# A change to a kernel

A Trainium2 kernel in raw Bass. Each change is traced through the code before it is run; then its result is given, and at the end why.

## The inputs

From the reference program:

~~~python
D_MODEL = 1024
BATCH = 1
SEQ = 256
DEPTH = 1
RET_HEADS = 8
RET_HEAD_DIM = 64
RET_WIDTH = RET_HEADS * RET_HEAD_DIM
RET_CHUNK = 128
MLA_HEADS = 8
MLA_NOPE_DIM = 64
MLA_ROPE_DIM = 32
MLA_V_DIM = 64
MLA_Q_RANK = 256
MLA_KV_RANK = 128
MLA_WIDTH = MLA_HEADS * MLA_V_DIM
MIX_WIDTH = RET_WIDTH + MLA_WIDTH
IN_WIDTH = 4 * RET_WIDTH + MLA_Q_RANK + MLA_KV_RANK + MLA_ROPE_DIM
D_FF = 2816
CONV_WIDTH = 3
Q_BLOCK = 128
ROPE_BASE = 10000.0
EPS = 1e-6
DEPTH_2 = 2
GRID_W = 64
CTX_LEN = 256
LN_EPS = 1e-5
HEAD_DIM = 64
N_HEADS_A = D_MODEL // (2 * HEAD_DIM)
V_DIM = 2 * HEAD_DIM
QK_W = N_HEADS_A * 2 * HEAD_DIM
V_W = N_HEADS_A * V_DIM
ATTN_OUT = V_W
ATTN_SCALE = HEAD_DIM ** -0.5
ROPE_AXIS_PAIRS = HEAD_DIM // 4
CHUNK = 128
SGU_GROUPS = 4
SGU_W = D_MODEL // 2
SGU_GC = SGU_W // SGU_GROUPS
AB_IN = 2 * QK_W + V_W + 2 * SGU_W
AB_OUT = ATTN_OUT + SGU_W
AB_SPLITS = [QK_W, 2 * QK_W, 2 * QK_W + V_W, 2 * QK_W + V_W + SGU_W]
POOL_WINDOWS = (2, 4, 8, 16)
P_HEADS = 8
def setup_inputs(seed=0):
    out = dict(first_inputs(seed))
    for name, value in second_inputs(seed + 1).items():
        if name != "x":
            out[name + "_2"] = value
    return out
def setup_inputs(seed=0):
    import zlib
    import numpy as np
    out = dict(_drawn_inputs(seed))
    spreads = {}
    factors = {'ret_gn_w': 21.324,
     'mla_q_norm_w': 8.0,
     'mla_kv_norm_w': 7.782,
     'ffn_norm_w': 3.328,
     'conv_b': 14.672,
     'ada_b_2': 2.952,
     'diff_lam_2': 5.43,
     'diff_norm_g_2': 21.4,
     'sgu_ln_g_2': 23.136,
     'sgu_ln_b_2': 47.829,
     'sgu_b_2': 7.76,
     'pool_scale_2': 4.804}
    for name, (base, spread) in spreads.items():
        noise = np.random.default_rng([zlib.crc32(name.encode()), seed]).standard_normal(out[name].shape)
        drawn = base * np.exp(spread * noise) if base else spread * noise
        out[name] = __import__('jax').numpy.asarray(drawn.astype(out[name].dtype))
    for name, factor in factors.items():
        out[name] = (out[name] * factor).astype(out[name].dtype)
    return out
~~~

## The kernel

This version passes the check below. Parts that the changes do not touch are left out, as marked.

~~~python
import math
import numpy as np
import concourse.bass as bass
from concourse import mybir
F32 = mybir.dt.float32
F32R = mybir.dt.float32r
F16 = mybir.dt.float16
U32 = mybir.dt.uint32
I32 = mybir.dt.int32
ALU = mybir.AluOpType
ACT = mybir.ActivationFunctionType
AX = mybir.AxisListType.X
# ... lines 13 to 28 left out
    at = 0
# ... lines 30 to 36 left out
T_IN, T_UQ, T_UKV, T_WO, T_UP, T_DN, T_AB, T_ABO = 0, 8, 10, 23, 31, 75, 97, 129
T_PEER = (141, 431)
T_PIN, T_PG, T_PO, T_END = 413, 421, 423, 703
STAGE = ([(T_IN, "in"), (T_UQ, "lat"), (T_UKV + 1, "in"), (T_WO, "wo"), (T_UP, "up"), (T_DN, "dn"), (T_AB, "ab"), (T_ABO, "abo"),
# ... lines 41 to 52 left out
AB_STEP = {(3 + s // 4, s % 4): s for s in range(11)}
AB_STEP.update({(6 + s // 4, s % 4): 11 + s for s in range(8)})
AB_TURN = {(1, 3): ("KTc", 0), (2, 0): ("KT", 0), (2, 2): ("QT", 0), (5, 2): ("KTc", 1), (5, 3): ("KT", 1),
           (6, 0): ("QT", 1)}
ABO_TILE = (0, 1, 4, 5, 2, 3)
def ab_step(s):
    first, s = 8 * (s // 11), s % 11
    return tuple(first + s - lag if lag <= s < lag + 8 else None for lag in (0, 1, 2, 3))
class Line:
    def __init__(self, sem):
        self.sem, self.n, self.when, self.strict = sem, 0, {}, False
    def mark(self, *events, by=1):
        self.n += by
        for e in events:
            self.when[e] = self.n
        return self.sem, by
    def at(self, event):
        return self.sem, self.when[event] if self.strict else self.when.get(event, 1)
# ... lines 71 to 79 left out
ADA_FRONT, ADA_LAST = 5, 11
def ada_plan():
# ... lines 82 to 97 left out
    for i, slot in enumerate(folds):
        put("fold", i, *slot)
# ... lines 100 to 115 left out
class Plan:
    def __init__(self, nc, A, out):
# ... lines 118 to 139 left out
        self.psum = nc.alloc_psum_tensor("psum", [128, 8, 512], F32)
        self.ps = [self.psum[:, i, :] for i in range(8)]
# ... lines 142 to 186 left out
        self.slb = a("slb", 35584, [128, 512])
        self.swt = a("swt", 36096, [128, 4, 128])
        self.lamr = a("lamr", 14336, [128, 384])
        self.QT = a("QT", 2048, [128, 8, 256])
        self.KT = a("KT", 4096, [128, 8, 512])
# ... lines 192 to 198 stand in the diff
        self.keys = a("keys", 16384, [128, 2048])
        self.cand = a("cand", 18432, [128, 2048])
        self.qT = a("qT", 20480, [128, 16, 256])
        self.sc = a("sc", 24576, [128, 2, 16, 128])
        self.eq = a("eq", 28672, [128, 2048], F16)
# ... lines 204 to 224 left out
        for key, at in (("abo", 30720), ("peer0", 2048), ("pool", 13312), ("peer1", 2048)):
# ... lines 226 to 239 left out
        self.nm, self.rz, self.hs, self.hr = s(32), s(64), s(16), s(16)
# ... lines 241 to 252 left out
        self.ada_pe = self.line("ada_pe")
# ... lines 254 to 272 left out
    def stage(self, name):
        return self.line(f"{name}_pe"), self.line(f"{name}_act"), self.line(f"{name}_dve")
# ... lines 275 to 282 left out
    def ada(self, i):
        return (self.aring, self.acc, self.abr, self.row) if i < ADA_FRONT else (
# ... lines 285 to 338 left out
def pe_fold(q, P, slot):
    for kind, i in ADA_PLAN.get(slot, []):
        if kind != "fold":
# ... lines 342 to 350 left out
        elif i in (9, 10):
# ... lines 352 to 354 left out
        if ADA_TASK[i][1] in (2, 5):
            for n in range(2):
                q.matmul(banks[n][:, :], P.ones[:, :], acc[:, ada_half(i), n * 512:(n + 1) * 512], start=True,
                         stop=True).then_inc(*P.ada_pe.mark(("gate", i, n), ("fold", i)))
        else:
            for z in range(2 if ada_two(i) else 1):
# ... lines 361 to 365 left out
                t.then_inc(*P.ada_pe.mark(("cols", i, z), ("fold", i)))
def fold_out(P, i):
    return (P.ada_act if ADA_TASK[i][1] in (2, 5) else P.ada_dve).at(("fold", i))
# ... lines 369 to 484 left out
def pe_mla_step(q, P, s):
# ... lines 486 to 488 left out
    n, nt, nv = heads(s, 0, 2, 4)
# ... lines 490 to 497 left out
    if nt is not None:
        b = P.ps[nt % 2 if nt < 6 else 4 + nt % 2]
        q.wait_ge(*act.at(("x", nt)))
        if nt == 0:
            q.wait_ge(*iact.at(("ev", 2, 0)))
        elif nt < 6:
            q.wait_ge(*(iact.at(("qkT", (nt + 1) // 2)) if nt % 2 else act.at(("pT", nt - 2))))
        for j in range(3):
            t = q.transpose(b[:, j * 128:(j + 1) * 128], P.esb[:, nt % 3, j * 128:(j + 1) * 128], P.ident[:, :])
        t.then_inc(*pe.mark(("turn", nt)))
    if nv is not None:
# ... lines 509 to 512 left out
        q.wait_ge(*act.at(("pT", nv)))
        q.matmul(P.ps[6][:, c], v[:, 0:128], P.mv[:, 0, c], start=True, stop=True)
        q.matmul(P.ps[7][:, c], v[:, 128:256], P.mv[:, 0, c], start=True, stop=False)
        q.matmul(P.ps[7][:, c], v[:, 256:384], P.mv[:, 1, c], start=False, stop=True).then_inc(*pe.mark(("o", nv)))
# ... lines 517 to 532 left out
def pe_ret_step(q, P, s):
    iact = P.stage("in")[1]
    pe, act, dve = P.stage("ret")
    n, nv = heads(s, 0, 2)
# ... lines 537 to 547 left out
    if nv is not None:
        b = P.ps[2 + nv // 4]
        o = [b[:, tb * 256 + nv % 4 * 64:tb * 256 + nv % 4 * 64 + 64] for tb in range(2)]
        v = [P.P5[:, tb, 1024 + nv * 64:1088 + nv * 64] for tb in range(2)]
        m = P.rT[:, nv % 2, :]
        if nv == 0:
            q.wait_ge(*iact.at(("ev", 3, 1)))
        q.wait_ge(*dve.at(("mask", nv)))
        q.matmul(o[0], m[:, 0:128], v[0], start=True, stop=True)
        q.matmul(o[1], m[:, 128:256], v[0], start=True, stop=False)
        q.matmul(o[1], m[:, 256:384], v[1], start=False, stop=True).then_inc(*pe.mark(("o", nv)))
def pe_mla_out(q, P):
    mdve = P.stage("mla")[2]
    pe = P.stage("wo")[0]
    for g in (2, 3):
# ... lines 563 to 568 left out
        t.then_inc(*pe.mark(("turn", g)))
def pe_turns(q, P, pe, banks, src, first, slot=None):
    for tb in range(2):
        if tb and slot:
            pe_fold(q, P, slot)
        for k in range(8):
# ... lines 575 to 581 left out
            if tb and k % 2:
                t.then_inc(*pe.mark(("turn", k // 2)))
SPLIT_LAST = [(c, p, (0, 1)) for c in range(2) for p in range(4 if c == 0 else 1)] + [
    (1, p, (tb,)) for tb in range(2) for p in range(1, 4)]
def pe_wo(q, P):
# ... lines 587 to 589 left out
    for j, halves in [(j, (0, 1)) for j in range(6)] + [(j, (tb,)) for tb in range(2) for j in (6, 7)]:
# ... lines 591 to 595 left out
        for ks in range(2):
            k = 2 * p + ks
# ... lines 598 to 600 left out
            for tb in halves:
                if k == 4:
                    q.wait_ge(*(rdve.at(("mask", 6 + tb)) if c else iact.at(("ev", 4, tb))))
                t = mm3(q, P.ps[(0, 4)[c] + tb][:, :], cut(x, lambda v: v[:, tb * 128:(tb + 1) * 128]),
                        cut(sl, lambda v: v[:, ks * 512:(ks + 1) * 512]), k == 4, k == 3)
                if ks == 1:
                    t.then_inc(*pe.mark(("k", c, k, tb), *([("used", n)] if tb else [])))
def pe_ret_out(q, P):
    rdve = P.stage("ret")[2]
    pe = P.stage("wo")[0]
    for g in range(2):
# ... lines 612 to 616 left out
        t.then_inc(*pe.mark(("turn", g)))
def pe_up(q, P):
# ... lines 619 to 623 left out
    for f in range(22):
        b = P.ps[f % 4]
        for part in range(2):
            n = T_UP + 2 * f + part
            sl = pe_take(q, P, n)
            if part == 0:
                if f >= 4:
                    q.wait_ge(*dve.at(("conv", f - 4)))
                elif f < 2:
# ... lines 633 to 658 left out
def pe_ab(q, P):
    dpe, dact, ddve = P.stage("dn")
    pe, act, dve = P.stage("ab")
    pe_turns(q, P, pe, (4, 5, 6, 7),
             lambda k, tb: (P.xr[:, tb, k * 128:(k + 1) * 128], (ddve if k // 4 else dact).at(("xn", tb, k // 4))),
             (ddve.at(("x2", 0, 0)), ddve.at(("x2", 0, 1)), ddve.at(("x2", 1, 0)), fold_out(P, 2)), ("dn_end",))
    for i, c in enumerate(AB_CHUNK):
        ctx = 2 <= c < 6
        for p in range(4):
            n = T_AB + 4 * i + p
            sl = pe_take(q, P, n)
            for ks in range(2):
                k = 2 * p + ks
                for z in range(2 if ctx else 1):
                    if i == 0:
                        q.wait_ge(*(ddve.at(("cR", k)) if z else dve.at(("lo", k))))
                    for tb in range(2):
                        if k == 0:
                            q.wait_ge(*ab_bank(P, i, z, tb))
                        t = mm3(q, P.ps[AB_BANK[i][z][tb]][:, :],
                                cut(both(P.cR if z else P.hT), lambda v: v[:, k, tb * 128:(tb + 1) * 128]),
                                cut(sl, lambda v: v[:, ks * 512:(ks + 1) * 512]), k == 0, k == 7)
                        end = ks == 1 and tb == 1 and z == (1 if ctx else 0)
                        if k == 7 or end:
                            t.then_inc(*pe.mark(("c", i, z, tb, k), *([("used", n)] if end else [])))
            if (i, p) in AB_TURN:
                pe_diff_turn(q, P, *AB_TURN[i, p])
            if (i, p) in AB_STEP:
                pe_diff_step(q, P, AB_STEP[i, p])
# ... lines 688 to 695 left out
def pe_diff_turn(q, P, name, hf):
    bact, bdve = P.stage("ab")[1:]
    pe, act, dve = P.stage("da")
    src = {"KTc": P.KC, "KT": P.K, "QT": P.Q}[name]
    for g in (2 * hf, 2 * hf + 1):
        if name == "QT":
            q.wait_ge(*dve.at(("KTc", g)))
        elif hf == 0:
            q.wait_ge(*bact.at(("turn", 2 * g + (1 if name == "KTc" else 5))))
        elif name == "KTc":
# ... lines 706 to 708 left out
        for kk in (2 * g, 2 * g + 1):
            for tb in range(2):
                q.wait_ge(*bdve.at(("evz", 3 * hf, tb) if name == "KTc" else ("rope", name, tb, hf)))
                o = kk % 2 * 256 + tb * 128
                t = q.transpose(P.ps[(6 if name == "KT" else 4) + g % 2][:, o:o + 128],
                                src[:, tb, kk * 128:(kk + 1) * 128], P.ident[:, :])
        t.then_inc(*pe.mark((name, g)))
def pe_diff_step(q, P, s):
    bact, bdve = P.stage("ab")[1:]
    pe, act, dve = P.stage("da")
# ... lines 719 to 728 stand in the diff
            q.matmul(P.ps[4 + m][:, :], P.QT[64 * m:64 * m + 64, h, tb * 128:(tb + 1) * 128],
                     P.KT[64 * m:64 * m + 64, h, :], start=True, stop=True).then_inc(*pe.mark(("s", n, m)))
    if nt is not None:
        q.wait_ge(*dve.at(("mixed", nt)))
        if nt % 8:
            q.wait_ge(*act.at(("eT", nt - 1)))
        for j in range(4):
            t = q.transpose(P.ps[6][:, j * 128:(j + 1) * 128], P.ex(nt, 0)[:, j * 128:(j + 1) * 128], P.ident[:, :])
        t.then_inc(*pe.mark(("turn", nt)))
    if nv is not None:
        q.wait_ge(*act.at(("eT", nv)))
        if nv % 8:
            q.wait_ge(*dve.at(("ao", nv - 1)))
        else:
            for tb in range(2):
                q.wait_ge(*bact.at(("ev", 2 + 3 * (nv // 8), tb)))
                q.wait_ge(*bdve.at(("evz", 2 + 3 * (nv // 8), tb)))
        for j in range(4):
            t = q.matmul(P.ps[7][:, 0:128], P.eT[:, nv % 2, j * 128:(j + 1) * 128],
                         P.VV[:, j, nv // 2 * 128:(nv // 2 + 1) * 128], start=j == 0, stop=j == 3)
        t.then_inc(*pe.mark(("o", nv)))
def pe_abo(q, P):
    bpe, bact, bdve = P.stage("ab")
    dpe, dact, ddve = P.stage("da")
    pe, act, dve = P.stage("abo")
    def turns(g, bank, free):
        q.wait_ge(*free)
        for k in (2 * g, 2 * g + 1):
            for tb in range(2):
                q.wait_ge(*(ddve.at(("head", tb, k // 4 * 4)) if k < 8 else bdve.at(("gated", tb))))
                o = k % 2 * 256 + tb * 128
                t = q.transpose(P.ps[bank][:, o:o + 128], P.MB[:, tb, k * 128:(k + 1) * 128], P.ident[:, :])
        t.then_inc(*pe.mark(("turn", g)))
    def tile(c, j, halves=(0, 1)):
        n = T_ABO + 6 * c + j
# ... lines 764 to 769 stand in the diff
                if k == 0 and tb == 0:
                    q.wait_ge(*dact.at(("x", 15, c)))
                elif k == 0:
                    q.wait_ge(*(ddve.at(("ao", 15)) if c else dact.at(("eT", 15))))
                t = mm3(q, P.ps[4 + c + 2 * tb][:, :],
                        cut(both(P.MT), lambda v: v[:, k, tb * 128:(tb + 1) * 128]),
                        cut(sl, lambda v: v[:, ks * 512:(ks + 1) * 512]), k == 0, k == 7)
                if ks == 1:
# ... lines 778 to 788 left out
    for g in range(2):
        turns(g, 2 + g, bact.at(("ev", 7, g)))
    pe_diff_step(q, P, 19)
    for g in range(2):
        turns(4 + g, g, bdve.at(("gated", g)))
    pe_diff_step(q, P, 20)
    tile(0, 0)
# ... lines 796 to 803 stand in the diff
        tile(1, j)
    for tb in range(2):
        for j in range(3, 6):
            tile(1, j, (tb,))
def pe_pool(q, P):
    vpe, vact, vdve = P.stage("peer0")
# ... lines 810 to 813 left out
    for c in range(2):
        for p in range(4):
            n = T_PIN + 4 * c + p
            sl = pe_take(q, P, n)
            for ks in range(2):
                k = 2 * p + ks
                if c == 0:
                    q.wait_ge(*dve.at(("lo", k)))
                for tb in range(2):
# ... lines 823 to 827 left out
                    t = mm3(q, P.ps[4 + 2 * c + tb][:, :],
                            cut(both(P.hT), lambda v: v[:, k, tb * 128:(tb + 1) * 128]),
                            cut(sl, lambda v: v[:, ks * 512:(ks + 1) * 512]), k == 0, k == 7)
                    if ks == 1:
                        t.then_inc(*pe.mark(("k", c, k, tb), *([("used", n)] if tb else [])))
    q.wait_ge(*P.line("pm_loaded").at("pm"))
    for k in range(8):
        b, hf = P.ps[(k // 2) % 2], (k % 2) * 256
        if k % 4 == 0:
            q.wait_ge(*act.at(("pp", k // 4, 1)))
        if k in (0, 2):
            q.wait_ge(*act.at(("turn", k + 1)))
        elif k in (4, 6):
            q.wait_ge(*dve.at(("mTf", (k - 4) // 2)))
        for tb in range(2):
            t = q.matmul(b[:, hf:hf + 256], P.pp[:, tb, k * 128:(k + 1) * 128], P.pm[:, k // 2, tb, :],
# ... lines 844 to 846 left out
    for gt in range(2):
        n = T_PG + gt
        sl = pe_take(q, P, n)
        for g in (2 * gt, 2 * gt + 1):
# ... lines 851 to 854 left out
            else:
                q.wait_ge(*act.at(("turn", 5 + 2 * g)))
# ... lines 857 to 862 left out
    for c, p, halves in SPLIT_LAST:
        n = T_PO + 4 * c + p
        sl = pe_take(q, P, n)
        for ks in range(2):
            k = 2 * p + ks
            if c == 0:
                q.wait_ge(*dve.at(("y_lo", k)))
            for tb in halves:
                if k == 0:
                    q.wait_ge(*act.at(("pp", tb, c)))
                t = mm3(q, P.ps[4 + c + 2 * tb][:, :],
                        cut(both(P.hT), lambda v: v[:, k, tb * 128:(tb + 1) * 128]),
                        cut(sl, lambda v: v[:, ks * 512:(ks + 1) * 512]), k == 0, k == 7)
                if ks == 1:
                    t.then_inc(*pe.mark(("k2", c, k, tb), *([("used", n)] if tb else []),
                                        *([("y", tb, c)] if k == 7 else [])))
def act_hi(q, P, n):
    while P.hi_next <= min(n, T_END - 1):
        m = P.hi_next
        P.hi_next += 1
        w = P.src[m].shape[1]
        if m == 0:
            for z in range(2):
                c = slice(512 * z, 512 * z + 512)
                q.wait_ge(*P.line(f"first{z}_loaded").at("first"))
                q.activation(P.spl[:, 0, c], P.ring[:, 0, c], ACT.Copy).then_inc(
                    *P.hi.mark(("first", z), *([0] if z else [])))
            continue
        q.wait_ge(*P.ld[m % SLOTS].at(m))
        if m >= SLOTS:
            q.wait_ge(*P.used(m - SLOTS))
        q.activation(P.spl[:, m % SLOTS, 0:w], P.ring[:, m % SLOTS, 0:w], ACT.Copy).then_inc(*P.hi.mark(m))
def act_gates(q, P, slot):
    for kind, i in ADA_PLAN.get(slot, []):
        l, qn = ADA_TASK[i if kind == "fold" else 0]
        if kind != "fold" or qn not in (2, 5):
# ... lines 899 to 904 left out
        for n in range(2):
            q.wait_ge(*P.ada_pe.at(("gate", i, n)))
            q.activation(row[:, n * 512:(n + 1) * 512], banks[n][0:1, :], ACT.Copy).then_inc(
                *P.ada_act.mark(("row", i, n), *([("fold", i)] if n else [])))
        q.wait_ge(*P.ada_act.at(("row", i, 1)))
        q.dma_start(P.gsc[j:j + 1, :], row).then_inc(*P.line(f"gate{j}_stored").mark("row", by=16))
def act_row(q, P, name, dst, r, w=1024):
    q.dma_start(dst, P.A["rows"][r:r + 1, 0:w].to_broadcast([128, w])).then_inc(
# ... lines 913 to 924 left out
def act_in(q, P):
# ... lines 926 to 932 left out
    for k in range(8):
        if k % 2 == 0:
            q.wait_ge(*P.line(f"xT{k // 2}_loaded").at("xT"))
        q.activation(P.hT[:, 0, k, :], P.xTf[:, k, :], ACT.Copy, scale=P.wcol("attn", k)).then_inc(*act.mark(("hT", k)))
        if k in (1, 3, 7):
            act_hi(q, P, (0, 1, 1, 2)[k // 2])
    q.dma_start(P.xr[:, :, :], A["x"].rearrange("(t p) d -> p t d", p=128)).then_inc(
        *P.line("x_loaded").mark("x", by=16))
    for i in range(5):
        for p in range(4):
            n = in_tile(i, p)
            act_hi(q, P, ahead(n))
            if n == 2:
                act_ready_sqrt(q, P, 7)
                act_hi(q, P, 5)
                act_rows(q, P)
            elif n == 3:
# ... lines 950 to 952 left out
            elif (i, p) == (1, 1):
                act_latents(q, P)
            elif (i, p) == (1, 2):
# ... lines 956 to 962 left out
            elif (i, p) in ((2, 1), (3, 0)):
# ... lines 964 to 966 left out
            elif (i, p) == (2, 3):
                act_mla_turned(q, P, "mqT", P.mqT)
            if i == 3:
                q.wait_ge(*P.stage("ret")[0].at(("qkT", p)))
                q.activation(P.qkT[:, 2 * p:2 * p + 2, :].rearrange("p k t -> p (k t)"), P.ps[1][:, :],
                             ACT.Copy).then_inc(*act.mark(("qkT", p)))
            if p == 3:
                if i == 1:
                    act_hi(q, P, T_UKV)
# ... lines 976 to 995 left out
def act_in_out(q, P, i, tb):
# ... lines 997 to 1003 left out
    else:
        q.activation(P.P5[:, tb, c * 512:c * 512 + w], b, ACT.Copy, scale=rs).then_inc(*act.mark(("ev", i, tb)))
# ... lines 1006 to 1023 left out
def act_up_latents(q, P):
# ... lines 1025 to 1027 left out
    for i, (lo, hi) in enumerate(((0, 480), (480, 768))):
        for tb in range(2):
            q.wait_ge(*pe.at(("mq", i, tb)))
            q.activation(P.mq[:, tb, lo // 96:hi // 96, :].rearrange("p h d -> p (h d)"),
                         P.ps[4 + 2 * i + tb][:, 0:hi - lo], ACT.Copy, scale=P.rs2[:, tb:tb + 1]).then_inc(
                *act.mark(("mq", i, tb)))
    act_hi(q, P, T_UKV + 2)
    q.wait_ge(*dve.at("rs3"))
    for c in range(2):
        for tb in range(2):
            q.wait_ge(*pe.at(("mk", c, tb)))
            v = P.ps[4 + 2 * c + tb][:, :].rearrange("p (h d) -> p h d", d=128)
            q.activation(P.mk[:, tb, 4 * c:4 * c + 4, 0:64], v[:, :, 0:64], ACT.Copy,
                         scale=P.rs3[:, tb:tb + 1]).then_inc(*act.mark(("mk", c, tb)))
            q.activation(P.mv[:, tb, c * 256:(c + 1) * 256].rearrange("p (h d) -> p h d", d=64), v[:, :, 64:128],
                         ACT.Copy, scale=P.rs3[:, tb:tb + 1]).then_inc(*act.mark(("mv", c, tb)))
def act_mla_turned(q, P, name, dst):
    pe, act, dve = P.stage("mla")
    for g in range(4):
        q.wait_ge(*pe.at((name, g)))
        q.activation(dst[0:96, 2 * g:2 * g + 2, :].rearrange("p k t -> p (k t)"), P.ps[4 + g][0:96, :],
                     ACT.Copy).then_inc(*act.mark((name, g)))
def act_mla_turned_back(q, P, s):
    pe, act, dve = P.stage("mla")
    nt = heads(s, 2)[0]
    if nt is not None:
        q.wait_ge(*pe.at(("turn", nt)))
        if nt >= 2:
            q.wait_ge(*pe.at(("o", nt - 2)))
        q.activation(P.sT[:, nt % 2, :], P.ps[nt % 2 if nt < 6 else 4 + nt % 2][:, 0:384], ACT.Copy).then_inc(
            *act.mark(("pT", nt)))
# ... lines 1059 to 1069 left out
def act_wo(q, P):
# ... lines 1071 to 1073 left out
    def turned(g):
        q.wait_ge(*pe.at(("turn", g)))
        for k in (2 * g, 2 * g + 1):
            p = P.ps[(2, 3, 6, 7)[g]][:, k % 2 * 256:k % 2 * 256 + 256]
            if k < 4:
                q.activation(P.hT[:, 0, k, :], p, ACT.Copy, scale=P.wcol("gn", k)).then_inc(*act.mark(("hi", k)))
            else:
                q.activation(P.mxm[:, 0, k - 4, :], p, ACT.Copy).then_inc(*act.mark(("hi", k)))
# ... lines 1082 to 1091 left out
    turned(2)
    turned(3)
    act_hi(q, P, T_WO + 3)
# ... lines 1095 to 1097 left out
    act_hi(q, P, T_WO + 4)
    q.wait_ge(*rdve.at(("gnb", 1)))
    q.activation(P.vr, P.vr, ACT.Sqrt).then_inc(*ract.mark("gnsd"))
    act_hi(q, P, T_WO + 6)
    turned(0)
    turned(1)
    act_hi(q, P, T_UP)
    squares(0, 0)
    squares(0, 1)
    for tb in range(2):
# ... lines 1108 to 1110 left out
        q.activation(half(P.hn, tb, 0), half(P.xr, tb, 0), ACT.Copy, scale=P.rs4[:, tb:tb + 1]).then_inc(
            *P.line("up_act").mark(("hn", tb, 0)))
        if tb == 0:
            act_hi(q, P, T_UP + 1)
# ... lines 1115 to 1118 left out
def act_consts_ab(q, P):
    A = P.A
    q.wait_ge(*P.stage("wo")[0].at(("turn", 1)))
# ... lines 1122 to 1129 left out
def act_up(q, P):
    wdve = P.stage("wo")[2]
    pe, act, dve = P.stage("up")
    for k in range(8):
        if k % 2 == 0:
            q.wait_ge(*pe.at(("turn", k // 2)))
        q.activation(P.hT[:, 0, k, :], P.ps[(2, 3, 6, 7)[k // 2]][:, k % 2 * 256:k % 2 * 256 + 256], ACT.Copy,
                     scale=P.wcol("ffn", k)).then_inc(*act.mark(("hi", k)))
    act_consts_ab(q, P)
    act_hi(q, P, T_UP + 1)
    for n in range(24):
        f = n - 1
        if n < 23:
            act_hi(q, P, T_UP + 2 * n + 2)
        if f >= 1:
            q.wait_ge(*dve.at(("prod", f - 1)))
            q.activation(P.aT[:, 0, f - 1, :], P.sg[:, (f - 1) % 2, :], ACT.Copy).then_inc(*act.mark(("aT", f - 1)))
# ... lines 1147 to 1156 left out
        if n < 22:
            act_hi(q, P, T_UP + 2 * n + 3)
# ... lines 1159 to 1163 left out
def act_down(q, P):
    pe, act, dve = P.stage("dn")
    for k in range(20):
        act_hi(q, P, T_DN + k + 2 + (k == 19))
        act_gates(q, P, ("dn", k))
        if 4 <= k < 20 and k % 2 == 0:
            j = k // 2 - 2
            if j == 0:
                q.wait_ge(*P.line("ctx_loaded").at("ctx"))
                q.wait_ge(*P.ada_dve.at(("fold", 1)))
# ... lines 1174 to 1177 left out
            q.activation(P.cR[:, 0, j, :], x, ACT.Copy).then_inc(*act.mark(("cR", j)))
    act_ready_sqrt(q, P, 1)
    for tb in range(2):
# ... lines 1181 to 1186 left out
        q.activation(half(P.xr, tb, 0), half(P.xr, tb, 0), ACT.Copy, scale=P.rs5[:, tb:tb + 1]).then_inc(
            *act.mark(("xn", tb, 0)))
        if tb == 0:
            act_hi(q, P, T_AB + 1)
            q.dma_start(P.lamr[:, 0:256], P.A["lam"].to_broadcast([128, 256])).then_inc(
                *P.line("lam_loaded").mark("lam", by=16))
def act_turned(q, pe, act, ps, tmp, scale, shift):
    for k in range(8):
        if k % 2 == 0:
            q.wait_ge(*pe.at(("turn", k // 2)))
        q.activation(tmp[:, k // 2, k % 2 * 256:k % 2 * 256 + 256], ps[k // 2][:, k % 2 * 256:k % 2 * 256 + 256],
                     ACT.Identity, scale=scale[:, k:k + 1], bias=shift[:, k:k + 1]).then_inc(*act.mark(("turn", k)))
# ... lines 1199 to 1219 stand in the diff
            elif (i, p) == (6, 1):
                q.wait_ge(*pe.at(("c", 5, 1, 1, 7)))
                act_ln_rows(q, P, "abo", 0, 0)
            elif (i, p) == (7, 1):
                for tb in range(2):
# ... lines 1225 to 1230 stand in the diff
                        d, f = P.Q[:, tb, c * 512:(c + 1) * 512], ACT.Copy
                    elif c < 4:
                        d, f = P.K[:, tb, (c - 2) * 512:(c - 1) * 512], ACT.Copy
                    elif c < 6:
                        d, f = P.VV[:, 2 + tb, (c - 4) * 512:(c - 3) * 512], ACT.Copy
                    else:
# ... lines 1237 to 1249 stand in the diff
            if n >= 3:
# ... lines 1251 to 1261 stand in the diff
        q.wait_ge(*act.now())
        q.activation(P.sqj[:, :], P.MB[:, tb, h * 128:(h + 1) * 128], ACT.Square,
                     accum_out=P.hs[:, 8 * tb + h:8 * tb + h + 1]).then_inc(*act.mark(("hs", nv)))
def act_head_rms(q, P, h0):
    act, dve = P.stage("da")[1:]
# ... lines 1267 to 1269 left out
def act_ln(q, P, key, act, dve, first):
    yy = P.ln[key][3][:, :].rearrange("p (t n) -> p t n", t=2)
    act_ready_sqrt(q, P, ("abo", "peer0", "pool", "peer1").index(key) + 2)
    for tb in range(2):
# ... lines 1274 to 1277 left out
        q.activation(half(P.xr, tb, 1), half(yy, tb, 1), ACT.Identity, scale=v, bias=P.lnb[:, tb:tb + 1]).then_inc(
            *act.mark(("ln", tb, 1)))
        if tb == 0:
            act_hi(q, P, first + 1)
def ln_out(act, dve, tb, c):
    return (act if c else dve).at(("ln", tb, c))
def act_abo(q, P):
    pe, act, dve = P.stage("abo")
    def turned(*groups):
        for g in groups:
            j = (0, 1, 4, 5, 2, 3).index(g)
            q.wait_ge(*pe.at(("turn", g)))
            if j >= 2:
                q.wait_ge(*dve.at(("lo", (0, 1, 4, 5, 2, 3)[j - 2])))
            elif j == 0:
                q.wait_ge(*dve.at("dg"))
            x, p = P.tmpm[:, j % 2, :], P.ps[(2, 3, 2, 3, 0, 1)[g]][:, :]
            if g < 4:
                q.activation(x, p, ACT.Copy, scale=P.dg).then_inc(*act.mark(("turn", g)))
            else:
# ... lines 1298 to 1309 stand in the diff
    act_hi(q, P, T_ABO + 12)
    act_ln(q, P, "abo", act, dve, T_PEER[0])
def act_peer(q, P, l):
    T = T_PEER[l]
    before = P.stage(("abo", "pool")[l])
    pe, act, dve = P.stage(f"peer{l}")
# ... lines 1316 to 1319 left out
    act_hi(q, P, T + 2)
# ... lines 1321 to 1325 left out
    for f in range(16):
        act_hi(q, P, T + f + 2)
        if f % 2:
            b = 2 * (f // 2 % 2)
            q.wait_ge(*pe.at(("q", f // 2)))
            q.activation(P.qT[:, f - 1:f + 1, :], P.psum[:, b:b + 2, 256:512], ACT.Copy).then_inc(
                *act.mark(("q2", f // 2)))
        for tb, g0 in SC_AFTER.get(f, ()):
            q.wait_ge(*pe.at(("sc", tb, g0)))
            q.activation(P.sc[:, tb, g0:g0 + 4, :].rearrange("p g n -> p (g n)"), P.ps[4 + 2 * tb + g0 // 4 % 2][:, :],
                         ACT.Copy).then_inc(*act.mark(("sc", tb, g0)))
    for p in range(32):
        act_hi(q, P, T + 16 + 2 * p + 2)
        if p:
            act_u2(q, P, l, p - 1)
        act_hi(q, P, T + 16 + 2 * p + 3)
# ... lines 1342 to 1347 left out
    for g in range(32):
        act_hi(q, P, T + 16 + 66 + 2 * g)
# ... lines 1350 to 1355 left out
        if g:
            act_hi(q, P, T + 16 + 67 + 2 * g)
        act_u(q, P, l, 31 + g)
    for j in range(128):
# ... lines 1360 to 1364 left out
        act_hi(q, P, T + 144 + min(j + 2, 128 if l == 0 else 127))
# ... lines 1366 to 1380 left out
def act_u2(q, P, l, p):
# ... lines 1382 to 1386 left out
    elif p == 32:
        q.wait_ge(*dve.at(("route", 1)))
    q.activation(P.S[:, 2 * p:2 * p + 2, :], P.psum[:, b:b + 2, 256:512], ACT.Copy).then_inc(*act.mark(("u2", p)))
# ... lines 1390 to 1394 left out
def act_ws(q, P, l, j):
# ... lines 1396 to 1400 left out
    q.activation(P.Ws[:, j % 3, 0, :], P.S[:, j, :], ACT.Copy).then_inc(*act.mark(("ws", j)))
def act_pool(q, P):
# ... lines 1403 to 1410 left out
    for c in range(2):
        for p in range(4):
            act_hi(q, P, T_PIN + 4 * c + p + 2)
        for tb in range(2):
            q.wait_ge(*pe.at(("k", c, 7, tb)))
            q.activation(half(P.pp, tb, c), P.ps[4 + 2 * c + tb][:, :], ACT.Copy).then_inc(*act.mark(("pp", c, tb)))
    act_hi(q, P, T_PO)
    for g in range(4):
        q.wait_ge(*pe.at(("e", g)))
        for e in range(2):
            k = 2 * g + e
            q.activation(P.mTf[:, k, :], P.ps[2 + g % 2][:, e * 256:(e + 1) * 256], ACT.Copy,
                         scale=P.wcol("ps", k)).then_inc(*act.mark(("e", k)))
        if g % 2:
            act_hi(q, P, T_PG + g // 2 + 2)
    act_hi(q, P, T_PO + 8)
# ... lines 1427 to 1437 left out
def hilo(q, L, dst, k, x, *event):
    q.tensor_copy(dst[:, 0, k, :], x).then_inc(*L.mark())
    q.wait_ge(*L.now())
    q.tensor_tensor(dst[:, 1, k, :], x, dst[:, 0, k, :].bitcast(F32), ALU.subtract).then_inc(*L.mark(*event))
def dve_ada(q, P, slot):
    for kind, i in ADA_PLAN.get(slot, []):
        if kind != "fold":
# ... lines 1445 to 1449 left out
            if k == 0:
                q.wait_ge(*P.abl[task % 2].at(task))
                if task:
                    q.wait_ge(*P.ada_pe.at(("fold", ada_reads(task))))
            for z in {"step0": (0,), "step1": (1,)}.get(kind, (0, 1) if ada_two(task) else (0,)):
# ... lines 1455 to 1463 left out
def dve_ada_cols(q, P, slot):
    for kind, i in ADA_PLAN.get(slot, []):
        if kind == "fold" and ADA_TASK[i][1] not in (2, 5):
            l, qn = ADA_TASK[i]
            nz = 2 if ada_two(i) else 1
            for z in range(nz):
                q.wait_ge(*P.ada_pe.at(("cols", i, nz - 1)))
                q.tensor_scalar(P.adx[:, qn, :] if z else P.adc[:, l, {0: 0, 1: 1, 3: 2, 4: 3}[qn], :],
                                P.ps[FOLD_BANK[i][0]][:, FOLD_AT[i] + 8 * z:FOLD_AT[i] + 8 * z + 8], 1.0 if qn in (1, 4) else 0.0,
                                None, ALU.add).then_inc(
                    *P.ada_dve.mark(("cols", i, z), *([("fold", i)] if z == nz - 1 else [])))
def dve_rope(q, L, dst, x, hf, cosA, sinA, scr, event):
    heads = x.shape[1]
    cb = bc(cosA.unsqueeze(1), [128, heads, hf])
    sb = bc(sinA.unsqueeze(1), [128, heads, hf])
    t1, t2, t3, t4 = (s[:, 0:heads * hf].rearrange("p (h f) -> p h f", f=hf) for s in scr)
    x1, x2 = x[:, :, 0:hf], x[:, :, hf:2 * hf]
# ... lines 1481 to 1486 left out
    q.tensor_tensor(dst[:, :, 0:hf], t1, t2, ALU.subtract).then_inc(*L.mark())
    q.tensor_tensor(dst[:, :, hf:2 * hf], t3, t4, ALU.add).then_inc(*L.mark(event))
# ... lines 1489 to 1501 left out
def split_lo(q, L, dst, x, scale, *event):
    if scale is None:
        q.tensor_tensor(dst[1], x, dst[0].bitcast(F32), ALU.subtract).then_inc(*L.mark(*event))
# ... lines 1505 to 1602 left out
def dve_mla_max(q, P, s):
# ... lines 1604 to 1612 left out
    elif n >= 3:
        q.wait_ge(*pe.at(("turn", n - 3)))
# ... lines 1615 to 1751 left out
def dve_down(q, P):
# ... lines 1753 to 1762 left out
    dve_lo(q, P, T_AB)
# ... lines 1764 to 1781 left out
def dve_ab(q, P):
    pe, act, dve = P.stage("ab")
    dpe, dact, ddve = P.stage("da")
# ... lines 1785 to 1787 left out
    dve_lo(q, P, T_AB + 1)
    dve_splits(q, P, P.tmpb, act, dve)
    dve_lo(q, P, T_AB + 2)
# ... lines 1791 to 1798 left out
    def rope(i, tb):
        c = AB_CHUNK[i]
        x, t, name = (P.Q, 0, "QT") if c < 2 else (P.K, 2, "KT")
# ... lines 1802 to 1804 left out
        v = x[:, tb, c % 2 * 512:c % 2 * 512 + 512].rearrange("p (h d) -> p h d", d=64)
        dve_rope(q, dve, v, v, 32, P.tab[:, t, tb, :], P.tab[:, t + 1, tb, :], [P.tmpb[:, j, 0:256] for j in range(4)],
                 ("rope", name, tb, c % 2))
    ropes = {(1, 0): (0, 0), (1, 1): (0, 1), (2, 0): (1, 0), (2, 1): (1, 1), (4, 1): (3, 0), (4, 2): (3, 1),
             (5, 0): (4, 0), (5, 1): (4, 1)}
    for i, c in enumerate(AB_CHUNK):
# ... lines 1811 to 1817 stand in the diff
                    for c2 in range(2):
                        x = half(P.xr, tb, c2)
                        q.tensor_tensor(x, x, P.fnr[:, c2 * 512:(c2 + 1) * 512], ALU.mult).then_inc(
                            *dve.mark(("x3", tb, c2)))
            name, hf = AB_TURN.get((i, p), ("", 0))
            if name == "KTc":
                if hf == 0:
                    q.wait_ge(*P.ada_pe.at(("fold", ADA_FRONT - 1)))
                for g in (2 * hf, 2 * hf + 1):
                    q.wait_ge(*dpe.at(("KTc", g)))
                    q.tensor_copy(P.KT[:, 2 * g:2 * g + 2, 0:256],
                                  P.ps[4 + g % 2][:, :].rearrange("p (k t) -> p k t", k=2)).then_inc(
                        *ddve.mark(("KTc", g)))
# ... lines 1831 to 1836 stand in the diff
                dve_lam(q, P, dve)
            elif (i, p) == (1, 3):
                q.wait_ge(*act.at("lm"))
# ... lines 1840 to 1847 stand in the diff
                dve_head_ms(q, P, 0)
            elif (i, p) == (6, 0):
                dve_head_rms(q, P, 0)
def dve_lam(q, P, dve):
    lj = P.lamr
    q.wait_ge(*P.line("lam_loaded").at("lam"))
# ... lines 1854 to 1858 left out
def dve_diff_max(q, P, s):
    pe, act, dve = P.stage("da")
    n = ab_step(s)[0]
    if n is not None:
        for m in range(2):
            q.wait_ge(*pe.at(("s", n, m)))
            q.tensor_reduce(P.nm[:, 2 * n + m:2 * n + m + 1], P.ps[4 + m][:, :], AX, ALU.max, negate=True).then_inc(
                *dve.mark(("mx", n, m)))
def dve_diff_mix(q, P, s):
    act, dve = P.stage("da")[1:]
    nm = ab_step(s)[1]
    if nm is not None:
        z = P.rz[:, 2 * nm:2 * nm + 2]
        e0, e1 = P.ex(nm, 0), P.ex(nm, 1)
        q.wait_ge(*act.at(("x", nm, 1)))
        q.reciprocal(z, z).then_inc(*dve.mark())
        q.wait_ge(*dve.now())
        if nm == 0:
# ... lines 1877 to 1881 left out
        q.scalar_tensor_tensor(out=e0, in0=e0, scalar=z[:, 0:1], in1=e1, op0=ALU.mult, op1=ALU.add).then_inc(
            *dve.mark(("mixed", nm)))
def dve_diff_out(q, P, s):
    pe, act, dve = P.stage("da")
    nv = ab_step(s)[3]
    if nv is not None:
        h, tb = nv // 2, nv % 2
        q.wait_ge(*pe.at(("o", nv)))
        q.tensor_copy(P.MB[:, tb, h * 128:(h + 1) * 128], P.ps[7][:, 0:128]).then_inc(*dve.mark(("ao", nv)))
def dve_head_ms(q, P, h0):
    act, dve = P.stage("da")[1:]
# ... lines 1893 to 1895 left out
def dve_head_rms(q, P, h0):
    act, dve = P.stage("da")[1:]
# ... lines 1898 to 1957 left out
def dve_abo(q, P):
    bpe, bact, bdve = P.stage("ab")
    pe, act, dve = P.stage("abo")
    def parts(*groups):
        for g in groups:
            x = P.tmpm[:, (0, 1, 4, 5, 2, 3).index(g) % 2, :].rearrange("p (k t) -> p k t", k=2)
            hi, lo = P.MT[:, 0, 2 * g:2 * g + 2, :], P.MT[:, 1, 2 * g:2 * g + 2, :]
            q.wait_ge(*act.at(("turn", g)))
# ... lines 1966 to 1969 left out
    for tb in range(2):
        q.wait_ge(*bpe.at(("gate", tb)))
        q.wait_ge(*bact.at(("ev", 7, tb)))
        for g in range(4):
            q.scalar_tensor_tensor(
                out=P.MB[:, tb, 1024 + g * 128:1152 + g * 128], in0=P.ps[tb][:, g * 128:(g + 1) * 128],
                scalar=P.wcol("sgb", g), in1=P.U[:, tb, g * 128:(g + 1) * 128], op0=ALU.add,
# ... lines 1977 to 1982 stand in the diff
    dve_diff_mix(q, P, 20)
    dve_diff_out(q, P, 20)
    dve_lo(q, P, T_ABO + 3)
    dve_diff_mix(q, P, 21)
    dve_diff_out(q, P, 21)
    dve_head_ms(q, P, 4)
    dve_lo(q, P, T_ABO + 4)
    dve_head_rms(q, P, 4)
    dve_lo(q, P, T_ABO + 5)
    parts(2, 3)
    dve_folds(q, P, dve, (0, 1))
    for n in range(6, 13):
        dve_lo(q, P, T_ABO + n)
# ... lines 1996 to 2015 left out
def dve_splits(q, P, tmp, act, dve, n=None):
    for k in range(2):
        q.wait_ge(*act.at(("turn", k)))
        hilo(q, dve, P.hT, k, tmp[:, 0, k * 256:(k + 1) * 256], ("lo", k))
    for g in range(1, 4):
        x = tmp[:, g, :].rearrange("p (k t) -> p k t", k=2)
        hi, lo = P.hT[:, 0, 2 * g:2 * g + 2, :], P.hT[:, 1, 2 * g:2 * g + 2, :]
        q.wait_ge(*act.at(("turn", 2 * g + 1)))
# ... lines 2024 to 2028 left out
def dve_modulated(q, P, key, pe, act, dve, n=None):
# ... lines 2030 to 2145 left out
def dve_lo(q, P, upto=None):
    while upto is None or P.lo_next <= upto:
        n = P.lo_next
        P.lo_next += 1
        if n == 0:
            for z in range(2):
                c = slice(512 * z, 512 * z + 512)
                q.wait_ge(*P.hi.at(("first", z)))
                q.tensor_tensor(P.low[:, 0, c], P.ring[:, 0, c], P.spl[:, 0, c].bitcast(F32),
                                ALU.subtract).then_inc(*P.lo_dve.mark(("first", z), *([0] if z else [])))
        elif lo_on_dve(n):
            w = P.src[n].shape[1]
            q.wait_ge(*P.hi.at(n))
            q.tensor_tensor(P.low[:, n % SLOTS, 0:w], P.ring[:, n % SLOTS, 0:w],
                            P.spl[:, n % SLOTS, 0:w].bitcast(F32), ALU.subtract).then_inc(*P.lo_dve.mark(n))
            dve_sums(q, P, n)
            if upto is None:
                return
# ... lines 2164 to 2178 left out
    P.sum_next[l] = p + 1
# ... lines 2180 to 2310 left out
def pe_peer(q, P, l):
# ... lines 2312 to 2320 left out
    for f in range(16):
        n = T + f
        sl = pe_take(q, P, n)
        if f == 0:
            q.wait_ge(*act.at(("turn", 3)))
        elif f == 2:
            q.wait_ge(*act.at(("turn", 7)))
# ... lines 2328 to 2395 left out
def pe_v(q, P, l, j, halves=(0, 1), chunks=(0, 1)):
# ... lines 2397 to 2472 left out
    after = {5: [("bias", 0), ("bias", 1)] + [("step", s) for s in range(ASLOTS)]}
# ... lines 2474 to 2524 left out
    P = Plan(nc, A, out)
# ... lines 2526 to 2581 left out
    I = {k: _np.asarray(v) for k, v in inputs.items()}
# ... lines 2583 to 2634 left out
~~~

## The check

Each version is built for the chip and then run in the instruction-level simulator with its race detector on. The run must end, and the outputs must be finite and agree with the reference within bounds. A version can fail by a data race, a semaphore race, a deadlock, NaN or inf, wrong values, a read of memory that it has not written, or a refusal by the build. The simulator fills memory that was never written with NaN and refuses most reads of bytes that still belong to an earlier tile.

## Change 1, to the kernel above

~~~diff
--- before.py
+++ after.py
@@ -192,7 +192,7 @@
         self.ex2 = a("ex2", 8192, [128, 2, 2, 512])
         self.ex1 = a("ex1", 27648, [128, 2, 512])
         self.eT = a("eT", 28672, [128, 2, 512])
-        self.sqj = a("sqj", 27136, [128, 128])
+        self.sqj = a("sqj", 25856, [128, 128])
         self.MT = a("MT", 17408, [128, 2, 12, 256], F32R)
         self.tmpm = a("tmpm", 25600, [128, 2, 512])
         self.S = a("S", 0, [128, 128, 256])
@@ -719,10 +719,10 @@
     n, nm, nt, nv = ab_step(s)
     if n is not None:
         h, tb = n // 2, n % 2
-        if n % 8 == 0:
-            q.wait_ge(*act.at(("QT", 2 * (n // 8) + 1)))
-            q.wait_ge(*dve.at(("KTc", 2 * (n // 8) + 1)))
-            q.wait_ge(*act.at(("KT", 2 * (n // 8) + 1)))
+        if n % 4 == 0:
+            q.wait_ge(*act.at(("QT", n // 4)))
+            q.wait_ge(*dve.at(("KTc", n // 4)))
+            q.wait_ge(*act.at(("KT", n // 4)))
         for m in range(2):
             if n % 8:
                 q.wait_ge(*act.at(("x", n - 1, m)))
@@ -764,6 +764,9 @@
         sl = pe_take(q, P, n)
         for ks in range(2):
             k = 2 * ABO_TILE[j] + ks
+            if (c, j, ks) == (0, 3, 1):
+                for g in range(2):
+                    turns(2 + g, 2 + g, act.at(("turn", g)))
             if c == 0:
                 q.wait_ge(*dve.at(("lo", k // 2)))
             for tb in halves:
@@ -796,8 +799,6 @@
     pe_diff_step(q, P, 21)
     for j in range(1, 4):
         tile(0, j)
-    for g in range(2):
-        turns(2 + g, 2 + g, act.at(("turn", g)))
     for j in range(4, 6):
         tile(0, j)
     for j in range(3):
@@ -1199,21 +1200,25 @@
 def act_ab(q, P):
     pe, act, dve = P.stage("ab")
     dpe, dact, ddve = P.stage("da")
+    def turned(i, p):
+        name, hf = AB_TURN.get((i, p), ("KTc", 0))
+        if name != "KTc":
+            dst, b = (P.KT[:, :, 256:512], 6) if name == "KT" else (P.QT, 4)
+            if name == "KT" and hf == 0:
+                q.wait_ge(*P.ada_pe.at(("fold", ADA_FRONT - 1)))
+            for g in (2 * hf, 2 * hf + 1):
+                q.wait_ge(*dpe.at((name, g)))
+                q.activation(dst[:, 2 * g:2 * g + 2, :], P.ps[b + g % 2][:, :].rearrange("p (k t) -> p k t", k=2),
+                             ACT.Copy).then_inc(*dact.mark((name, g)))
     q.wait_ge(*dve.at("folds"))
     act_turned(q, pe, act, P.ps[4:8], P.tmpb, P.adc[:, 0, 1, :], P.adc[:, 0, 0, :])
     act_hi(q, P, T_AB + 1)
     for i, c in enumerate(AB_CHUNK):
         for p in range(4):
-            act_hi(q, P, T_AB + 4 * i + p + 2)
-            name, hf = AB_TURN.get((i, p), ("KTc", 0))
-            if name != "KTc":
-                dst, b = (P.KT[:, :, 256:512], 6) if name == "KT" else (P.QT, 4)
-                if name == "KT" and hf == 0:
-                    q.wait_ge(*P.ada_pe.at(("fold", ADA_FRONT - 1)))
-                for g in (2 * hf, 2 * hf + 1):
-                    q.wait_ge(*dpe.at((name, g)))
-                    q.activation(dst[:, 2 * g:2 * g + 2, :], P.ps[b + g % 2][:, :].rearrange("p (k t) -> p k t", k=2),
-                                 ACT.Copy).then_inc(*dact.mark((name, g)))
+            if (i, p) != (7, 3):
+                act_hi(q, P, T_AB + 4 * i + p + 2)
+            if p < 3:
+                turned(i, p)
             if (i, p) == (1, 2):
                 q.wait_ge(*dve.at("lm"))
                 q.activation(P.lm[:, 2:4], P.lm[:, 0:2], ACT.Exp).then_inc(*act.mark("lm"))
@@ -1225,6 +1230,8 @@
                     q.wait_ge(*dve.at(("gvar", tb)))
                     v = P.gag[:, 2 * tb + 1:2 * tb + 2]
                     q.activation(v, v, ACT.Sqrt).then_inc(*act.mark(("gsd", tb)))
+            elif (i, p) == (7, 3):
+                act_diff_turned(q, P, AB_STEP[i, p])
             if p == 3:
                 for tb in range(2):
                     if c < 2:
@@ -1237,13 +1244,18 @@
                         d, f = (P.U, P.GV)[c - 6][:, tb, :], ACT.Gelu_apprx_tanh
                     q.wait_ge(*pe.at(("c", i, 0, tb, 7)))
                     q.activation(d, P.ps[AB_BANK[i][0][tb]][:, :], f).then_inc(*act.mark(("ev", i, tb)))
+                turned(i, p)
             if (i, p) in AB_STEP:
-                act_diff_step(q, P, AB_STEP[i, p])
+                act_diff_exp(q, P, AB_STEP[i, p])
+                if (i, p) != (7, 3):
+                    act_diff_turned(q, P, AB_STEP[i, p])
+                act_diff_square(q, P, AB_STEP[i, p])
             if (i, p) == (5, 3):
                 act_head_rms(q, P, 0)
-def act_diff_step(q, P, s):
+    act_hi(q, P, T_ABO + 1)
+def act_diff_exp(q, P, s):
     pe, act, dve = P.stage("da")
-    n, nm, nt, nv = ab_step(s)
+    n = ab_step(s)[0]
     if n is not None:
         for m in range(2):
             q.wait_ge(*dve.at(("mx", n, m)))
@@ -1251,11 +1263,17 @@
                 q.wait_ge(*pe.at(("turn", n - 3)))
             q.activation(P.ex(n, m), P.ps[4 + m][:, :], ACT.Exp, bias=P.nm[:, 2 * n + m:2 * n + m + 1],
                          accum_out=P.rz[:, 2 * n + m:2 * n + m + 1]).then_inc(*act.mark(("x", n, m)))
+def act_diff_turned(q, P, s):
+    pe, act, dve = P.stage("da")
+    nt = ab_step(s)[2]
     if nt is not None:
         q.wait_ge(*pe.at(("turn", nt)))
         if nt >= 2:
             q.wait_ge(*pe.at(("o", nt - 2)))
         q.activation(P.eT[:, nt % 2, :], P.ps[6][:, :], ACT.Copy).then_inc(*act.mark(("eT", nt)))
+def act_diff_square(q, P, s):
+    pe, act, dve = P.stage("da")
+    nv = ab_step(s)[3]
     if nv is not None:
         h, tb = nv // 2, nv % 2
         q.wait_ge(*dve.at(("ao", nv)))
@@ -1298,12 +1316,15 @@
                 q.activation(x, p, ACT.Copy).then_inc(*act.mark(("turn", g)))
     act_hi(q, P, T_ABO + 2)
     turned(0, 1)
-    act_diff_step(q, P, 19)
+    act_diff_turned(q, P, 19)
+    act_diff_square(q, P, 19)
     turned(4, 5)
-    act_diff_step(q, P, 20)
+    act_diff_turned(q, P, 20)
+    act_diff_square(q, P, 20)
     act_hi(q, P, T_ABO + 3)
     act_ready_sqrt(q, P, 6)
-    act_diff_step(q, P, 21)
+    act_diff_turned(q, P, 21)
+    act_diff_square(q, P, 21)
     act_head_rms(q, P, 4)
     act_hi(q, P, T_ABO + 5)
     turned(2, 3)
@@ -1811,7 +1832,8 @@
         for p in range(4):
             if p == 0 and i and AB_BANK[i - 1][1]:
                 evz(i - 1)
-            dve_lo(q, P, T_AB + 4 * i + p + 2)
+            if (i, p) != (7, 3):
+                dve_lo(q, P, T_AB + 4 * i + p + 2)
             if (i, p) == (0, 1):
                 q.wait_ge(*P.line("fnr_loaded").at("fnr"))
                 for tb in range(2):
@@ -1831,6 +1853,7 @@
             if (i, p) in AB_STEP:
                 dve_diff_max(q, P, AB_STEP[i, p])
                 dve_diff_mix(q, P, AB_STEP[i, p])
+                dve_diff_out(q, P, AB_STEP[i, p])
             if (i, p) in ropes:
                 rope(*ropes[i, p])
             if (i, p) == (1, 2):
@@ -1840,8 +1863,6 @@
                 q.tensor_tensor(P.lam, P.lm[:, 3:4], P.lm[:, 2:3], ALU.subtract).then_inc(*dve.mark())
                 q.wait_ge(*dve.now())
                 q.tensor_scalar(P.lam, P.lam, LAM_INIT, None, ALU.subtract).then_inc(*dve.mark("lam"))
-            if (i, p) in AB_STEP:
-                dve_diff_out(q, P, AB_STEP[i, p])
             if i == 7 and p < 3:
                 dve_gate_norm(q, P, p, act, dve)
             if (i, p) == (5, 3):
@@ -1977,6 +1998,7 @@
                 op1=ALU.mult).then_inc(*bdve.mark(*([("gated", tb)] if g == 3 else [])))
     dve_diff_mix(q, P, 19)
     dve_diff_out(q, P, 19)
+    dve_lo(q, P, T_ABO + 1)
     parts(0, 1)
     dve_lo(q, P, T_ABO + 2)
     parts(4, 5)
~~~

### Trace

1. The diff, hunk by hunk.
- Plan: `sqj` moves from word 27136 to 25856.
- `pe_diff_step`: the waits on QT, KTc and KT go from every eighth `n`, index `2*(n//8)+1`, to every fourth, index `n//4`. Banks 4 and 5.
- `pe_abo.tile`: `turns(2 + g, 2 + g, ...)` moves from between tiles 3 and 4 into tile (0,3), before `ks` 1.
- `act_ab`: the QT/KT copies become `turned(i, p)`, placed after the `ev` drain when `p == 3`. `act_hi` is skipped at (7,3) and T_ABO+1 is done at the end. `act_diff_turned(18)` precedes `ev` 7.
- `act_diff_step` is split in three; `act_abo` calls the turned and square parts.
- `dve_ab`: `dve_lo` skips (7,3); `dve_diff_out` comes before rope. `dve_abo` gains `dve_lo(T_ABO + 1)`.

2. The address of `sqj`. Layout units are 4-byte words: `ex1` at 27648 with 2*512 words ends at 28672, where `eT` starts. `tmpm` at 25600 with [128, 2, 512] covers 25600 to 26624; slot 0 is 25600 to 26112. The new `sqj`, 128 words, covers 25856 to 25984, which is columns 256 to 383 of `tmpm` slot 0. The old place, 27136, was above 26624. Do the two live at the same time?

3. Times of use. `act_abo` runs `turned(0, 1)`, which writes `P.tmpm[:, j % 2, :]`: group 0 in slot 0, group 1 in slot 1. The next call sequence is `act_diff_turned(q, P, 19)` and `act_diff_square(q, P, 19)`. Step 19 has s % 11 = 8, so n is None, nm = 15, nt = 14, nv = 13. The square waits `dve.at(("ao", 13))` and its own engine, then writes `P.sqj[:, :]`. On VectorE, `dve_diff_out(19)` marks ao 13, and only afterwards comes `parts(0, 1)`, which reads `tmpm` slot 0 for group 0. Does anything make the square wait for that read? Its waits are ao 13 and ACT's own count; the wait on `lo` exists only in `turned(4, 5)`, which follows. The write of `sqj` is therefore unordered with the VectorE read of slot 0, and it lands on the turned group 0 after ACT wrote it. This is a race on SBUF, with spoiled MT data in the second of group 0's two k blocks.

4. The same address at steps 20 and 21. After `turned(4, 5)` group 4 is in slot 0; square(20) waits ao 14, which VectorE makes after `parts(4, 5)`, so that read is past in program order. Square(21) likewise comes before `turned(2, 3)`. Of steps 19 to 21, only step 19 is exposed.

5. The score waits at n = 0 (step 0, slot (3,0)). The waits are QT 0, KTc 0, KT 0. Heads h = n//2 are 0 and 1 for n = 0..3, which group 0 holds, so the operands are covered; n = 4 takes group 1. The bank is a separate matter: scores write `P.ps[4 + m]`, and QT group 1 sat in ps[5]. PE has run chunk 3's first tile since. Chunks 2 and 3 both drain context banks, and turns occupy 4 to 7 in between, which suggests chunk 3 waits for `ev` 2, issued by ACT after QT 1. `ab_bank` is left out, so this stays unproved.

6. The same at n = 8 (step 11, slot (6,0)). PE runs `pe_diff_turn("QT", 1)` and directly afterwards `pe_diff_step(11)`. The turn puts g = 2 in ps[4] and g = 3 in ps[5]. The step waits QT 2, KTc 2, KT 2, and since n % 8 is 0 there is no wait on `x`. It then writes s(8,0) to ps[4] and s(8,1) to ps[5]. ACT copies QT 2 from ps[4], marks one count, then copies QT 3 from ps[5] and marks the next. PE waits for only the first. Does another wait cover QT 3? The KTc 3 wait inside the turn concerns the earlier VectorE read, and KT 3 precedes QT 2 on ACT. None covers it. Before the change QT 3 was awaited. So the matmul into bank 5 is unordered with ACT's read of bank 5. The Trainium skill, on its PSUM page, says a TensorE write with a ScalarE read on the same bank and quadrant raises a collision and the read can return wrong data.

7. ACT at (7,3): step 18 gives n = 15, nt = 13, nv = 12. `act_diff_turned(18)` waits turn 13 and o 11. PE reaches turn 13 after the scores of 15, which wait x 14, and mixed 13 comes from step 17. None of these needs `ev` 7, so there is no cycle. eT slot 1 was last read by o 11, which is awaited.

8. `turned` at p = 3: only KT 1 at (5,3) is affected. `ev` 5 waits for chunk 5's matmuls, issued before the KT turn, so ACT does not block PE.

9. `dve_diff_out` earlier: o(nv) needs eT(nv) and ao(nv-1) from the previous step. For nv = 0 and 8 it needs `evz` 2 and 5, produced at p = 0 of chunks 3 and 6, before steps 3 and 14. No cycle closes.

10. Tile T_ABO+1 = 130: ACT rounds it at the end of `act_ab`, VectorE after step 19. PE takes it first in `tile(0, 1)`, after step 21, so nothing before waits on it.

11. The moved turns in tile (0,3): ABO_TILE[3] is 5, so ks 1 is k = 11. The transposes for g = 2, 3 reuse banks 2 and 3 after act turn 0 and 1, and wait head 4, which does not rest on the tile. PE's accumulating banks are 4 and 6, untouched.

12. Weighing. At least two accesses lack an order: s(8,1) against ACT's copy of QT 3 in PSUM bank 5, met first, and `sqj` against `tmpm` slot 0 at step 19. Both follow from printed lines and need no unlucky schedule for a race detector. The wrong values they could give come later than the report. No deadlock was found. The forecast is a data race.

Verdict before the run: it fails with a data race (chance of passing: 3 in 100).

### Result

The version failed with a data race.

~~~text
PsumBankConflict: PSUM bank conflict (core 0): PE WRITE(psum) and the earlier Activation READ(psum) both use PSUM bank 5, partitions 0-31, and nothing orders them: the earlier instruction is Activation instruction #428 and engine PE is only synchronized with Activation instructions through #427.
Prior Instruction I-16257 : ACT Activation wait:S[s_da_pe]>=44 out=[dt.float32@QT_111_set+1536:[[2048, 128], [1, 512]]] in=[dt.float32@psum_set+2560:[[4096, 128], [1, 512]], 0, 1, 0] func=ActivationFunctionType.Copy  update:S[s_da_act]++1
Current Instruction I-3239 :  PE Matmult out=[dt.float32@psum_set+2560:[[4096, 128], [1, 512]]] in=[dt.float32@KT_112_set+264192:[[4096, 64], [1, 512]], dt.float32@QT_111_set+132096:[[2048, 64], [1, 128]]] start_tensor_calc=True stop_tensor_calc=True tile_size=(64, 128) tile_position=(64, 0)  update:S[s_da_pe]++1
~~~

## Trying a fix

Step 6 found it: PE's Matmult is s(8,1) into bank 5, Activation #428 is the QT 3 copy from bank 5 (`QT`+1536), and #427 is QT 2, awaited through `n // 4`. Bank 5 needs its own wait. Step 3's `sqj` overlap is mended too.

~~~diff
--- before.py
+++ after.py
@@ -193,5 +193,5 @@
         self.ex1 = a("ex1", 27648, [128, 2, 512])
         self.eT = a("eT", 28672, [128, 2, 512])
-        self.sqj = a("sqj", 25856, [128, 128])
+        self.sqj = a("sqj", 27392, [128, 128])
         self.MT = a("MT", 17408, [128, 2, 12, 256], F32R)
         self.tmpm = a("tmpm", 25600, [128, 2, 512])
@@ -727,4 +727,6 @@
             if n % 8:
                 q.wait_ge(*act.at(("x", n - 1, m)))
+            else:
+                q.wait_ge(*act.at(("QT", 2 * (n // 8) + m)))
             q.matmul(P.ps[4 + m][:, :], P.QT[64 * m:64 * m + 64, h, tb * 128:(tb + 1) * 128],
                      P.KT[64 * m:64 * m + 64, h, :], start=True, stop=True).then_inc(*pe.mark(("s", n, m)))
~~~

Each score bank now waits for the QT copy that reads it; ACT issues both copies without needing the scores, so no cycle appears. `sqj` ends at 27520, below `ex1` and above `tmpm`. If `tmpb` starts at 25600, which is likely but left out, the place is the upper half of slot 3, clear of the rope scratch. An unprinted tile there, or a fault hidden in the later steps, is the main risk. Chance of passing: 71 in 100.

The patched version passed the check.

The check passed, so the reported bank 5 conflict is gone. The `else` wait cures it; nothing was run on a chip. The second score at n = 8 again waits for the copy of QT 3, as before the change; the first score still waits only for its own group. At n = 0 the patch names QT 1 in the same way; whether another wait already covered it there rests on the left-out `ab_bank`. The `sqj` move was not tested alone, and where `tmpb` lies was, as stated, a guess at left-out lines.

## Why change 1 failed

Two engines may not be in one PSUM bank and quadrant at once. By the PSUM page of the Trainium skill, a TensorE write beside a ScalarE read there raises `PSUM_COLLISION`, and the read can return wrong data. Before the change the index `2 * (n // 8) + 1` ordered both banks, though as an operand wait it seemed only to guard QT. A chip is exposed whenever the matmul writes bank 5 before the copy has finished reading it (not run).

The trace in hindsight. The forecast of a data race was right, and step 6 decided it, with the pair that was reported. Step 5 rested on the left-out `ab_bank`, and said so; the absence of an earlier report at n = 0 is consistent with it but names no wait there.

Step 3, the second fault, recounts from the printed lines: `sqj` lay inside `tmpm` slot 0, and at step 19 nothing made the square wait for `parts(0, 1)`. The first run stopped before reaching it, so no run showed it. The patched version lacks that overlap, since 27392 to 27520 is above the end of `tmpm`, 26624, and below `ex1` at 27648.

To carry over. When a wait is narrowed to the operands' group, check also what else it protected: here, at n = 8, the later group's index was the only wait guarding the PSUM bank that the second matmul overwrites. Each bank's last reader on the other engine must still be ordered before the new write, by that wait or by another.
